# Hybrid trunk: state-space mixer, attention and two feed-forward layers

A Trainium2 kernel in Tile, and a series of changes to it. Each change is traced through the code, then its result is given.

The mixer runs four head groups of nine chunks of up to 116 tokens; between the parts of a chunk it pulls steps from the generator `work`, one weight block on one of the three token tiles `TT` per step. Rows of activations live in 28 `Q` slots, short temporaries in eight `U` slots, and matmul results in PSUM banks under the tags `mm`, `sm`, `lg` and `ex`. Gated rows of groups 0 to 2 are spilled to DRAM, their square sums go to `ms_d`, and `gate_factors` turns these into the factors `gr_d`. `out_proj` then multiplies high and low parts with the weights and adds into the rows `h`, after which feed-forward, attention and a second feed-forward follow. Dependencies through tiles are tracked automatically, while `manual_schedule` fixes the order on PE, DVE, Activation and Pool in the group loop and the remaining `work` steps of the mixer.

## The inputs

The reference program's inputs, by name, type and shape:

~~~text
x: float32 [1, 1024, 1024]
meta_tokens: float32 [16, 1024]
ssd_norm: float32 [1, 1024]
ssd_w_in: float32 [1, 1024, 5152]
ssd_conv_w: float32 [1, 4, 3072]
ssd_conv_b: float32 [1, 3072]
ssd_dt_bias: float32 [1, 32]
ssd_a_log: float32 [1, 32]
ssd_d_skip: float32 [1, 32]
ssd_gate_norm: float32 [1, 2048]
ssd_w_out: float32 [1, 2048, 1024]
kv_norm: float32 [1024]
w_kv: float32 [1024, 2048]
sb_norm: float32 [1, 1024]
sb_w_q: float32 [1, 1024, 1024]
sb_w_o: float32 [1, 1024, 1024]
ffn_norm: float32 [2, 1024]
ffn_w_up: float32 [2, 1024, 5632]
ffn_conv_w: float32 [2, 3, 5632]
ffn_conv_b: float32 [2, 5632]
ffn_w_down: float32 [2, 2816, 1024]
final_norm: float32 [1024]
~~~

## The kernel

This version passes the check below. Parts that the changes do not touch are left out, as marked.

~~~python
from contextlib import ExitStack
from itertools import chain, cycle
import concourse.bass as bass
import concourse.tile as tile
from concourse import mybir
from concourse._compat import with_exitstack
F32 = mybir.dt.float32
F32R = mybir.dt.float32r
AF = mybir.ActivationFunctionType
ALU = mybir.AluOpType
P = 128
D = 1024
KD = D // P
META = 16
SEQ = 1024
L = META + SEQ
EPS = 1e-6
CB = 116
CH = [(c * CB, min(CB, L - c * CB)) for c in range(9)]
TT = [(0, 348), (348, 348), (696, 344)]
TW = 352
QW = 1056
HALO = 4
NQ = 28
NFT = 12
HB = 2
FW = 264
class Tokens:
    def __init__(self, at, lead):
        self.at, self.lead = at, lead
        self.n = L - at
        self.half, self.tile = self.n // 2, self.n // 4
        self.wide = [(t, self.tile) for t in (0, self.tile)] if self.half > 512 else [(0, self.half)]
    def span(self, j):
        a = self.lead if j == 0 else 0
        return self.tile * j - a, self.tile + a
    def part(self, x):
        a = self.lead if x == 0 else 0
        return self.half * x - a, self.half + a
FFN = Tokens(0, 0), Tokens(META, HB)
GROUPS = 4
GH = 8
HEADS = GROUPS * GH
DI = 2048
ST = 128
FF = 2816
KF = FF // P
PAIRS = 8
SMB, LGB = 3, 2
NPOOL = 3
DT0 = 0
LAG = 2
NW = 8
SUMS = ((6, 1), (3, 6), (7, 6), (3, 5), (5, 7)), ((4, 7), (2, 1))
LPOOL = ((2, 2), (2, 4), (2, 6), (2, 7))
ORD = ((0, 0), (1, 0), (0, 1), (1, 1), (0, 2), (1, 2))
XB, SQD = 9, (1, 4, 7)
SCALE = 0.125
SHARES = (3,) + 7 * (2,) + (1,), 3 * (4, 3, 3), 3 * (4, 3, 3), (3,) + 7 * (2,) + (3,)
PIECE = 256
_PAR = {}
# ... lines 62 to 69 left out
NPAR = _n
# ... lines 71 to 79 left out
class Trunk:
    def __init__(self, ctx, tc, a):
        self.tc, self.nc, self.a = tc, tc.nc, a
        nc = self.nc
        self.cp = ctx.enter_context(tc.tile_pool(name="cp", bufs=1))
        self.qp = ctx.enter_context(tc.tile_pool(name="qp", bufs=NQ))
        self.tmps = ctx.enter_context(tc.tile_pool(name="up", bufs=8))
        self.wp = ctx.enter_context(tc.tile_pool(name="wp", bufs=3))
        self.mp = ctx.enter_context(tc.tile_pool(name="mp", bufs=2, space=bass.MemoryType.PSUM))
        self.sp = ctx.enter_context(tc.tile_pool(name="sp", bufs=SMB, space=bass.MemoryType.PSUM))
        self.dp = ctx.enter_context(tc.tile_pool(name="dp", bufs=1, space=bass.MemoryType.DRAM))
# ... lines 91 to 93 left out
    def nm(self, s):
        self.n += 1
        return f"{s}_{self.n}"
    def Q(self, s, dt=F32):
        return self.qp.tile([P, QW], dt, tag="Q", name=self.nm(s))
    def tmp(self, s):
        return self.tmps.tile([P, TW], F32, tag="U", name=self.nm(s))
    def mm(self, s="mm"):
        return self.mp.tile([P, 512], F32, tag="mm", name=self.nm(s))
    def sm(self, s="sm"):
        return self.sp.tile([P, 512], F32, tag="sm", name=self.nm(s))
    def lg(self, s="lg"):
        return self.sp.tile([P, 512], F32, tag="lg", name=self.nm(s), bufs=LGB)
    def ex(self, s="ex"):
        return self.sp.tile([P, 512], F32, tag="ex", name=self.nm(s), bufs=1)
    def small(self, s):
        return self.cp.tile([P, 4], F32, tag=s, name=self.nm(s), bufs=4)
    def par(self, name, i=0, w=1):
        o, _ = _PAR[name]
        return self.params[:, o + i : o + i + w]
    def consts(self):
        nc, cp = self.nc, self.cp
        self.params = cp.tile([P, NPAR], F32, tag="params", name="params")
        nc.gpsimd.dma_start(self.params, self.a["params"])
        self.ident = cp.tile([P, P], F32, tag="ident", name="ident")
# ... lines 119 to 121 left out
        self.one = cp.tile([P, 1], F32, tag="one", name="one")
        nc.vector.memset(self.one, 1.0)
        self.ones = cp.tile([P, P], F32, tag="ones", name="ones")
        nc.vector.memset(self.ones, 1.0)
        self.eps = cp.tile([P, 1], F32, tag="eps", name="eps")
        nc.vector.memset(self.eps, EPS)
        self.zero = cp.tile([P, HALO], F32, tag="zero", name="zero")
        nc.vector.memset(self.zero, 0.0)
        self.past = cp.tile([P, CB], F32, tag="past", name="past")
# ... lines 131 to 133 left out
    def load_w(self, src, n, gain=None, out=None):
        nc = self.nc
        w32 = self.wp.tile([P, 1024], F32, tag="w32", name=self.nm("w32"))
        nc.sync.dma_start(w32[:, :n], src)
        if gain is not None:
            v = w32[:, :n].rearrange("p (k c) -> p k c", k=KD)
            g = gain.unsqueeze(2).to_broadcast([P, KD, n // KD])
            pieces(nc.gpsimd, v, v, g, ALU.mult)
        wh, wl = out or [self.wp.tile([P, 1024], F32R, tag=t, name=self.nm(t)) for t in ("wh", "wl")]
        nc.scalar.activation(wh[:, :n], w32[:, :n], AF.Copy)
        pieces(nc.gpsimd, wl[:, :n], w32[:, :n], wh[:, :n].bitcast(F32), ALU.subtract)
        return wh, wl
    def mm3(self, out, wh, wl, uh, ul, first, last, joins=False):
        mm = self.nc.tensor.matmul
        mm(out, wh, uh, start=first, stop=False, skip_group_check=joins)
        mm(out, wh, ul, start=False, stop=False, skip_group_check=joins)
        mm(out, wl, uh, start=False, stop=last, skip_group_check=joins)
    def split(self, t, s, eng=None, tiles=TT):
        nc = self.nc
        hi, lo = self.Q(s + "h", F32R), self.Q(s + "l", F32R)
        for s0, n in tiles:
            c = slice(s0, s0 + n)
            nc.scalar.activation(hi[:, c], t[:, c], AF.Copy)
            (eng or nc.vector).tensor_tensor(lo[:, c], t[:, c], hi[:, c].bitcast(F32), op=ALU.subtract)
        return hi, lo
    def split_half(self, t, s):
        x, n = self.Q(s, F32R), t.shape[-1]
        hi, lo = x[:, :n], x[:, QW // 2 : QW // 2 + n]
        self.nc.scalar.activation(hi, t, AF.Copy)
        self.nc.vector.tensor_tensor(lo, t, hi.bitcast(F32), op=ALU.subtract)
        return hi, lo
    def ln_exp(self):
        self.tc.keep_in_program_order(self.nc.scalar.preload_act_table_set("natural_log_exp_and_others"))
# ... lines 167 to 212 left out
    def norm(self, h, j, u):
        s0, n = TT[j]
        if u is None:
            u = [(self.Q("uh", F32R), self.Q("ul", F32R)) for _ in range(KD)] + [self.rp.tile([P, QW], F32, tag="r", name=self.nm("r"))]
        rows = [h[k][:, s0 : s0 + n] for k in range(KD)]
        for k in range(KD):
            self.parts(rows[k], u[k], s0, n, None, self.nc.gpsimd if (j, k) in LPOOL else self.nc.vector)
        sums = self.square_sum(rows, n, D)
        factors = lambda: self.rstd(sums, n, D, u[KD][:, HALO + s0 : HALO + s0 + n], j == 0)
        if j < 2:
            factors()
        else:
            self.late_factors = factors
        return u
    def scaled_project(self, w, u, j, q=None, bank=None):
        s0, n = TT[j]
        ps = self.project(w, u, j, 0, bank=bank)
        q = self.tmp("q") if q is None else q
        self.nc.vector.tensor_tensor(q[:, :n], ps[:, :n], u[KD][:, HALO + s0 : HALO + s0 + n], op=ALU.mult)
        return q
# ... lines 233 to 241 left out
    def project(self, w, u, j, halo, m=P, kb=KD, bank=None):
# ... lines 243 to 248 left out
        return ps
    def conv(self, ps, out, n, taps, halo, wcol, bcol, between=lambda: None):
        nc = self.nc
        o = halo - taps + 1
# ... lines 253 to 256 left out
    def load_x(self, pool, mx):
        nc, a = self.nc, self.a
        H = HEADS
        ss = self.cp.tile([P, 9], F32, tag="ss0", name="ss0")
        nc.vector.memset(ss, 1.0)
        wdt = self.wp.tile([P, 1024], F32, tag="w32", name="wdt")
        self.ln_exp()
        d = self.dp.tile([KD, P, L], F32, tag="h0_d", name="h0_d")
        r9 = mx.tile([P, 3, 3], F32, tag="r9", name="r9")
        dt = self.ex("dtr")
        xs = []
        for c, (t0, n) in enumerate(CH):
            xt = pool.tile([P, D], F32, tag="x", name=self.nm("x"), bufs=XB)
# ... lines 270 to 283 left out
        def stream(j):
            s0, nn = TT[j]
            x3 = xs[3 * j : 3 * j + 3]
            for i in range(3):
                c = 3 * j + i
                n = CH[c][1]
                t = self.wp.tile([P, D], F32, tag="wl", name=self.nm("junk"))
# ... lines 291 to 324 left out
    def by_rows(self, eng, dst, src, n):
        m = n // 16 * 16
        for r in (slice(0, m), slice(m, n)):
            if r.start < r.stop:
                eng.dma_start(dst[r], src[r])
    def spill(self, rows, name):
        d = self.dp.tile([len(rows), P, L], F32, tag=name, name=name)
        for k, t in enumerate(rows):
            self.nc.gpsimd.dma_start(d[k], t[:, :L])
        return d
    def spill_tile(self, rows, d, s0, n):
        for k, t in enumerate(rows):
            self.nc.sync.dma_start(d[k, :, s0 : s0 + n], t[:, s0 : s0 + n])
    def fetch(self, src, s, t=None, front=0):
        t = self.Q(s) if t is None else t
        self.nc.sync.dma_start(t[:, front : front + L], src)
        if front:
            self.nc.gpsimd.tensor_copy(t[:, :front], self.zero[:, :front])
        return t
    def accumulate(self, h, f, s0, n, w, ks, front=0, bank=None, base=0):
        ps = (bank or (self.ex if f % 3 == 2 else self.mm))("acc")
        c, o = slice(s0 - base, s0 - base + n), slice(front + s0, front + s0 + n)
        for i, (hi, lo) in enumerate(ks):
            wh, wl = w(i, f)
            self.mm3(ps[:, :n], wh, wl, hi[:, c], lo[:, c], i == 0, i == len(ks) - 1)
        self.nc.vector.tensor_tensor(h[f][:, o], h[f][:, o], ps[:, :n], op=ALU.add)
    def dt_path(self, ps, r9, cp):
        nc, a = self.nc, self.a
        H, C = HEADS, 9 * HEADS
        heads = cp.tile([P, 2, H], F32, tag="heads", name="heads")
# ... lines 355 to 358 left out
        G = 3 * H
# ... lines 360 to 366 left out
        self.cols = cp.tile([P, 3, 9, H], F32, tag="cols", name="cols")
        R = slice(0, CB), slice(0, C)
# ... lines 369 to 394 left out
        self.cd = cp.tile([P, 9, H], F32, tag="cd", name="cd")
# ... lines 396 to 399 left out
        self.acs_d = self.dp.tile([9, H, CB], F32, tag="acs_d", name="acs_d")
        self.ea_d = self.dp.tile([9, H, CB], F32, tag="ea_d", name="ea_d")
# ... lines 402 to 412 left out
    def in_block(self, u, col, cv, out):
        nc = self.nc
        def tile(w, j):
            s0, n = TT[j]
            ps = self.project(w, u, j, HALO, bank=self.ex if j == 2 else None)
            t = out[0][:, s0 : s0 + n]
            self.conv(ps, t, n, 4, HALO, lambda i: self.par("ssd_conv_w", cv * 4 + i), self.par("ssd_conv_b", cv), self.settle)
            self.open.append(lambda: nc.scalar.activation(t, t, AF.Silu))
        return self.a["w_in"][col // P], tile
    def in_group(self, u, g, out):
# ... lines 423 to 425 left out
            def first(w, j):
                if j == 0:
                    row.append(self.Q("xbc"))
                    out.append(row[0])
                tile(w, j)
# ... lines 431 to 433 left out
    def gate_group(self, u, g, x, acc, later):
        nc = self.nc
        tt = nc.vector.tensor_tensor
        def block(q):
            def tile(w, j):
                s0, n = TT[j]
                ps = self.project(w, u, j, 0, bank=self.ex if j == 2 else None)
                z = self.tmp("z")
                nc.scalar.activation(z[:, :n], ps[:, :n], AF.Silu)
                self.settle()
                later(j, lambda: product(j, z))
            def product(j, z):
                s0, n = TT[j]
                xq = x[q][:, s0 : s0 + n]
                tt(xq, xq, z[:, :n], op=ALU.mult)
                self.open.append(lambda: square(j, z))
            def square(j, z):
                s0, n = TT[j]
                nc.scalar.activation(z[:, :n], x[q][:, s0 : s0 + n], AF.Square)
                if q == 0:
                    acc[j] = z
                elif q == 1:
                    nc.vector.scalar_tensor_tensor(acc[j][:, :n], acc[j][:, :n], EPS * (DI // GROUPS) / P, z[:, :n], op0=ALU.add, op1=ALU.add)
                else:
                    tt(acc[j][:, :n], acc[j][:, :n], z[:, :n], op=ALU.add)
            return self.a["w_in"][4 * g + q], tile
        return [block(q) for q in range(4)]
    def gate_norm(self, g, x, acc, j):
        s0, n = TT[j]
        if g < 3:
            ps, sums = self.sm("ms"), acc.pop(j)
            self.nc.tensor.matmul(ps[:, :n], self.ones, sums[:, :n], start=True, stop=True)
            self.nc.scalar.activation(sums[:1, :n], ps[:1, :n], AF.Copy)
            self.nc.sync.dma_start(self.ms_d[g : g + 1, s0 : s0 + n], sums[:1, :n])
            return
        r = self.rstd([acc.pop(j)], n, DI // GROUPS)
        for q in range(4):
            xq = x[q][:, s0 : s0 + n]
            self.nc.vector.scalar_tensor_tensor(xq, xq, self.par("gate_norm", 4 * g + q), r, op0=ALU.mult, op1=ALU.mult)
    def gate_factors(self):
        nc = self.nc
        m, k, width = 104, 10, DI // GROUPS
        gf = self.tmp("gf")
        s, y, b = (gf[:m, 3 * k * i : 3 * k * i + 3 * k] for i in range(3))
        view = lambda d: d.rearrange("g (p c) -> p g c", c=k)
        nc.sync.dma_start(s.rearrange("p (g c) -> p g c", c=k), view(self.ms_d))
        self.ln_exp()
        nc.scalar.activation(y, s, AF.Ln, scale=1.0 / width)
        nc.scalar.activation(y, y, AF.Exp, scale=-0.5)
        nc.vector.tensor_tensor(b, y, y, op=ALU.mult)
        nc.vector.scalar_tensor_tensor(b, b, -0.5 / width, s, op0=ALU.mult, op1=ALU.mult)
        nc.vector.scalar_tensor_tensor(y, b, 1.5, y, op0=ALU.add, op1=ALU.mult)
        nc.sync.dma_start(view(self.gr_d), y.rearrange("p (g c) -> p g c", c=k))
    def settle(self):
        todo, self.open = self.open, []
        for f in todo:
            f()
    def stream(self, blocks, w0=None):
        calls = {}
        todo = []
        for src, f in blocks:
            if isinstance(src, tuple):
                for j in range(3):
                    calls[3 * len(todo) + src[j]] = lambda f=f, j=j: f(j)
            else:
                todo.append((src, f))
# ... lines 500 to 513 left out
    def ssd_decays(self, g, ct, c, pool):
# ... lines 515 to 518 left out
        dk = pool.tile([P, 1024], F32, tag="D", name=self.nm("D"))
        dk = dk[:n, : GH * CB].rearrange("p (h l) -> p h l", h=GH)
        nc.sync.dma_start(dk, self.acs_d[c, h0 : h0 + GH].unsqueeze(0).to_broadcast([n, GH, CB]))
        dk = dk[:, :, :n]
        ce = None
        if c:
            ce = pool.tile([P, GH * CB], F32, tag="E", name=self.nm("E"), bufs=2)
            ce = ce.rearrange("p (h l) -> p h l", h=GH)
            nc.sync.dma_start(ce, self.ea_d[c, h0 : h0 + GH].unsqueeze(0).to_broadcast([P, GH, CB]))
            ce = ce[:, :, :n]
        yield dk, ce
        for i in range(GH):
            nc.vector.tensor_scalar(dk[:, i], dk[:, i], self.cols[:n, 1, cc, h0 + i : h0 + i + 1], 0.0, op0=ALU.subtract, op1=ALU.min)
        nc.scalar.activation(dk, dk, AF.Exp)
        yield
# ... lines 534 to 536 left out
    def ssd_front(self, g, x, bt, ct, c, dk, pool):
# ... lines 538 to 552 left out
        if c < 8:
            bk = pool.tile([P, P], F32, tag="bk", name=self.nm("bk"), bufs=2)
            nc.scalar.activation(bk[:n], pcb[:n, P : 2 * P], AF.Copy)
        cbm = pool.tile([P, CB], F32, tag="cbm", name=self.nm("cbm"), bufs=2)
        tt(cbm[:n, :n], pcb[:n, :n], self.past[:n, :n], op=ALU.mult)
        xdt = pool.tile([P, GH, 64], F32, tag="xdt", name=self.nm("xdt"), bufs=2)
        tt(xdt[:n], px, self.cols[:n, 0, cc, h0 : h0 + GH].unsqueeze(2).to_broadcast([n, GH, 64]), op=ALU.mult)
        tt(dk, dk, cbm[:n, :n].unsqueeze(1).to_broadcast([n, GH, n]), op=ALU.mult)
        if c < 8:
            xde = pool.tile([P, GH, 64], F32, tag="xde", name=self.nm("xde"), bufs=2)
            pieces(nc.gpsimd, xde[:n], xdt[:n], self.cols[:n, 2, cc, h0 : h0 + GH].unsqueeze(2).to_broadcast([n, GH, 64]), ALU.mult)
        return xdt, xde, bk
    def ssd_back(self, g, x, c, dk, ce, xdt, xde, bk, states, pool):
# ... lines 566 to 571 left out
        if c < 8:
            ps = self.lg("S")
            nc.tensor.matmul(ps, bk[:n], xde[:n].rearrange("p h d -> p (h d)"), start=True, stop=True)
            psv = ps.rearrange("p (h d) -> p h d", h=GH)
            if c == 0:
                new = pool.tile([P, GH, 64], F32, tag="state", name=self.nm("state"), bufs=2)
                nc.scalar.activation(new, psv, AF.Copy)
            else:
                nc.vector.tensor_tensor(new, new, psv, op=ALU.add)
# ... lines 581 to 587 left out
        for q in range(4):
            nc.vector.scalar_tensor_tensor(x[q][:, t0:e], x[q][:, t0:e], self.par("d_skip", 4 * g + q),
                                           py[:, q * CB : q * CB + n], op0=ALU.mult, op1=ALU.add)
        scaled = None
        if c < 7:
            scaled = pool.tile([P, GH, 64], F32, tag="state", name=self.nm("state"), bufs=2)
            cn = 3 * ((c + 1) % 3) + (c + 1) // 3
            pieces(nc.gpsimd, scaled, new, self.cd[:, cn, h0 : h0 + GH].unsqueeze(2).to_broadcast([P, GH, 64]), ALU.mult)
        return new, scaled
    def mixer(self, mx):
        with self.tc.tile_pool(name="start", bufs=3) as pool:
            hd, u, *dt = self.load_x(pool, mx)
            dt = self.dt_path(*dt, mx)
        with self.tc.tile_pool(name="ssd", bufs=3) as pool:
            yd, rows = [None] * 4, [[] for _ in range(4)]
            accs = [{} for _ in range(4)]
            done, waiting = [], []
            self.ms_d, self.gr_d = (self.dp.tile([3, L], F32, tag=t, name=t) for t in ("ms_d", "gr_d"))
            def later(j, f):
                if 3 * j + 2 < len(done):
                    f()
                else:
                    waiting.append((j, f))
            def gate(g):
                def norm(j):
                    if j == 0 and g < 3:
                        yd[g] = self.spill(rows[g][:4], f"y{g}_d")
                    self.gate_norm(g, rows[g], accs[g], j)
                return self.gate_group(u, g, rows[g], accs[g], later if g == 3 else lambda j, f: f()) + [((1, 2, 3), norm)]
            into = lambda g: self.in_group(u, g, rows[g])
            blocks = into(1) + gate(0) + into(2) + gate(1) + into(3) + gate(2) + gate(3)
            for n, _ in enumerate(self.stream(into(0))):
                if n % 3 == 2:
                    next(dt, None)
                if n == 14:
                    w0 = self.load_w(blocks[0][0], D)
            work = self.stream(blocks, w0)
            E = mybir.EngineType
            with self.tc.manual_schedule(engines={E.PE, E.DVE, E.Activation, E.Pool}):
                ahead = self.ssd_decays(0, rows[0][5], 0, pool)
                dk, ce = next(ahead)
                for g in range(GROUPS):
                    *x, bt, ct = rows[g]
                    share, given = SHARES[g], 0
                    state = None, None
                    for c in range(9):
                        if g == c == 0:
                            next(work)
                            given = 1
                        for _ in ahead:
                            pass
                        begun = False
                        ops = self.ssd_front(g, x, bt, ct, c, dk, pool)
                        now = dk, ce
                        for _ in range(sum(share[: c + 1]) - given):
                            next(work)
                            if not begun:
                                begun = True
                                nxt = (g, ct, c + 1) if c < 8 else (g + 1, rows[g + 1][5], 0) if g < 3 else None
                                ahead = self.ssd_decays(*nxt, pool) if nxt else iter([(None, None)])
                                dk, ce = next(ahead)
                            else:
                                next(ahead, None)
                            given += 1
                        state = self.ssd_back(g, x, c, *now, *ops, state, pool)
                        if g == 3:
                            done.append(c)
                            todo, waiting[:] = waiting[:], []
                            for w in todo:
                                later(*w)
                            if c == 7:
                                self.gate_factors()
                                y0 = self.fetch_y(yd[0])
                next(work)
                r = [self.tmp("r0") for _ in TT]
                for t, (s0, n) in zip(r, TT):
                    self.nc.sync.dma_start(t[:, :n], self.gr_d[0:1, s0 : s0 + n].to_broadcast([P, n]))
                y0 = y0, [self.Q("yh", F32R) for _ in y0]
                for j in range(3):
                    self.split_y(0, *y0, j, r[j])
                    next(work, None)
                for _ in work:
                    pass
        return hd, rows[3][:4], yd, list(zip(y0[1], y0[0]))
    def fetch_y(self, d):
        y = [self.Q("y", F32R) for _ in range(4)]
        for q in range(4):
            self.nc.sync.dma_start(y[q][:, :L].bitcast(F32), d[q])
        return y
    def split_y(self, g, y, hi, j, r):
        nc = self.nc
        s0, n = TT[j]
        for q in range(4):
            lo, h, t = y[q][:, s0 : s0 + n], hi[q][:, s0 : s0 + n], self.tmp("t")[:, :n]
            nc.vector.scalar_tensor_tensor(t, lo.bitcast(F32), self.par("gate_norm", 4 * g + q), r[:, :n], op0=ALU.mult, op1=ALU.mult)
            nc.scalar.activation(h, t, AF.Copy)
            nc.vector.tensor_tensor(lo, t, h.bitcast(F32), op=ALU.subtract)
    def out_proj(self, hd, y3, yd, ops, pool):
        a = self.a
        h = [None] * KD
        banks = cycle((self.mm, self.lg, self.ex, self.mm, self.lg))
        for g in range(3):
            if g:
                r = self.rp.tile([P, QW], F32, tag="r", name=self.nm("r"))
                self.nc.sync.dma_start(r[:, :L], self.gr_d[g : g + 1].to_broadcast([P, L]))
                y = self.fetch_y(yd[g])
                hi = [self.Q("yh", F32R) for _ in y]
                for j, (s0, n) in enumerate(TT):
                    self.split_y(g, y, hi, j, r[:, s0 : s0 + n])
                ops = list(zip(hi, y))
            for f in range(KD):
                w = self.load_w(a["w_out_f"][g, f], 4 * P)
                if g == 0:
                    h[f] = self.fetch(hd[f], "h", front=HB)
                for s0, n in TT:
                    self.accumulate(h, f, s0, n, lambda i, f: (w[0][:, i * P : i * P + P], w[1][:, i * P : i * P + P]), ops, HB, next(banks))
        half = lambda x: [self.split_half(y3[q][:, L // 2 * x : L // 2 * (x + 1)], "y") for q in range(4)]
        first = half(0)
        ws = [self.load_wd(a["w_out"][12 + i], i < 2) for i in range(4)]
        return self.enter_ffn(0, h, [(ws, lambda: first), (ws, lambda: half(1))], pool)
    def load_wd(self, src, row):
        return self.load_w(src, D, out=[self.Q("w", F32R) for _ in range(2)] if row else None)
    def enter_ffn(self, layer, h, last, pool):
        nc, g = self.nc, FFN[layer]
        FN, S = g.tile, g.half
        r = self.rp.tile([P, QW], F32, tag="r", name=self.nm("r"))
        if not g.lead:
            nc.gpsimd.tensor_copy(r[:, :HB], self.zero[:, :HB])
        d = self.dp.tile([KD, P, g.n], F32, tag=f"hm{layer}", name=f"hm{layer}")
        banks = cycle((self.mm, self.lg, self.ex, self.mm, self.lg))
        ms, made = {}, {}
        def operands(x):
            made[x] = last[x][0], last[x][1]()
        def tile(j, work):
            ws, ops = made[j // 2]
            ms[j] = self.sm("ms")
            for f in range(KD):
                self.accumulate(h, f, *g.span(j), lambda i, f: (ws[i][0][:, f * P : f * P + P], ws[i][1][:, f * P : f * P + P]), ops, HB, next(banks), g.part(j // 2)[0])
                self.square_row(ms[j], h, f, *g.span(j))
                next(work, None)
        def factors(j):
            s0, n = g.span(j)
            c = r[:, HB + s0 : HB + s0 + n]
            b, ps = self.tmp("y")[:, :n], ms.pop(j)[:, :n]
            if j % 2 == 0:
                self.ln_exp()
# ... lines 734 to 739 left out
        def rest():
            forms.append(form_tiles())
            yield from self.forms(layer, h, r, 1, forms[1], pool)
        def form_tiles():
            out = {}
            def own(i):
                hl = self.Q("bh", F32R), self.Q("bl", F32R)
                out[i] = [tuple(x[:, k * FW : k * FW + HB + FN] for x in hl) for k in range(KD // 2)]
            def wide():
                wide = [(self.Q("bh", F32R), self.Q("bl", F32R)) for _ in range(KD // 4)]
                for x in wide[1]:
                    nc.gpsimd.memset(x.bitcast(F32)[:, HB + 2 * FN : 2 * FW], 0.0)
                both = [tuple(x[:, k % 2 * 2 * FW : k % 2 * 2 * FW + HB + 2 * FN] for x in wide[k // 2]) for k in range(KD // 2)]
                out[1] = [tuple(x[:, : HB + FN] for x in hl) for hl in both]
                out[5] = [tuple(x[:, FN :] for x in hl) for hl in both]
                return both
            return out, own, wide
        def store(x):
            for k in range(KD):
                nc.sync.dma_start(d[k, :, S * x : S * (x + 1)], h[k][:, HB + S * x : HB + S * (x + 1)])
        w0 = self.up_weights(layer, 0, pool)
        ws0 = next(w0)
# ... lines 762 to 777 left out
    def square_row(self, ms, h, f, s0, n):
        q = self.tmp("sq")[:, :n]
        self.nc.scalar.activation(q, h[f][:, HB + s0 : HB + s0 + n], AF.Square)
        self.nc.tensor.matmul(ms[:, :n], self.ones, q, start=f == 0, stop=f == KD - 1, skip_group_check=True)
    def ft(self, pool, s="ft"):
        return pool.tile([P, FW], F32, tag="ft", name=self.nm(s), bufs=NFT)
    def forms(self, layer, h, r, t, tiles, pool):
        nc, gain, FN = self.nc, f"ffn_norm{layer}", FFN[layer].tile
        N, N2 = HB + FN, HB + 2 * FN
        K = range(KD // 2)
# ... lines 788 to 792 left out
        def product(ks):
            for k in ks:
                nc.vector.scalar_tensor_tensor(h[k][:, new], h[k][:, new], self.par(gain, k), r[:, new], op0=ALU.mult, op1=ALU.mult)
        def parts(hls, xs):
            for hl, x in zip(hls, xs):
                nc.scalar.activation(hl[0], x, AF.Copy)
                nc.vector.tensor_tensor(hl[1], x, hl[0].bitcast(F32), op=ALU.subtract)
        def form(i, xs):
            own(i)
            parts(out[i], xs)
        def minus(xs, ys, place=None):
            place = place or [self.ft(pool)[:, :N] for _ in K]
            for o, x, y in zip(place, xs, ys):
                nc.vector.tensor_tensor(o, x, y, op=ALU.subtract)
            return place
# ... lines 808 to 827 left out
    def up_weights(self, layer, b, pool):
        nc, a = self.nc, self.a
        H = D // 2
        tt = lambda out, x, y, op: pieces(nc.gpsimd, out, x, y, op)
        g, v = (self.wp.tile([P, 1024], F32, tag="w32", name=self.nm("w32")) for _ in range(2))
        nc.sync.dma_start(g, a["w_up"][layer, b])
        nc.sync.dma_start(v, a["w_up"][layer, KF + b])
        x, y = (pool.tile([P, QW], F32, tag="x32", name=self.nm("x32"), bufs=2) for _ in range(2))
        def parts(t, n, own):
            p, tags = (pool, ("fh", "fl")) if own else (self.wp, ("wh", "wl"))
            hi, lo = (p.tile([P, 1024], F32R, tag=tag, name=self.nm(tag)) for tag in tags)
            nc.scalar.activation(hi[:, :n], t, AF.Copy)
            tt(lo[:, :n], t, hi[:, :n].bitcast(F32), op=ALU.subtract)
            return hi, lo
# ... lines 842 to 851 left out
    def up(self, layer, w0, forms, rest, pool):
        nc = self.nc
        tt = nc.vector.tensor_tensor
        FN = FFN[layer].tile
        N = HB + FN
        cw, cb = f"ffn_conv_w{layer}", f"ffn_conv_b{layer}"
        d = self.dp.tile([KF, P, FFN[layer].n], F32, tag=f"g{layer}", name=f"g{layer}")
# ... lines 859 to 871 left out
            def done(g, v, j):
                self.last_up = tt(g[:, :FN], g[:, :FN], v[:, :FN], op=ALU.mult)
                nc.sync.dma_start(d[b, :, FN * j : FN * j + FN], g[:, :FN])
            def copy(ps):
                s = self.ft(pool)
                nc.scalar.activation(s[:, :N], ps[:, :N], AF.Copy)
                return s
# ... lines 879 to 914 left out
    def down(self, layer, gd, hd, pool, after, each=None):
        nc, a = self.nc, self.a
        FN, S, H = FFN[layer].tile, FFN[layer].half, D // 2
# ... lines 918 to 920 left out
        ADD, SUB = ALU.add, ALU.subtract
        half = lambda j: slice(S - S * j, 2 * S - S * j)
        def behind(ins, other, reason):
            nosync = mybir.DependencyInfo(mybir.DependencyClass.NoSync, mybir.DependencyReason.DATA)
            self.tc.add_manual_dep(ins.ins, other.ins.name, nosync, reason=reason)
        lows = []
        def behind_low(ins, n):
            if len(lows) >= n:
                behind(ins, lows[-n], "behind the low part in front")
        def pair(t, w):
            return t[:, : 2 * w].rearrange("p (q c) -> p q c", q=2)
        class Set:
            def __init__(me, s):
                me.k, me.b, me.w = 2 * s, {}, {}
                me.tags = iter([(pool, "fh"), (pool, "fl"), (pool, "fh"), (pool, "fl")] if s % 2 else [(self.wp, "w32"), (pool, "x32"), (self.wp, "w32"), (self.wp, "w32")])
            def load_g(me, i, j):
                me.b[i, j] = pair(self.Q("b"), QW // 2)[:, :, :S]
                nc.sync.dma_start(me.b[i, j], gd[NW * i + me.k : NW * i + me.k + 2, :, half(j)].rearrange("q p c -> p q c"))
            def load_w(me, j, i):
                p, tag = next(me.tags)
                t = p.tile([P, QW if tag == "x32" else 1024], F32, tag=tag, name=self.nm("w"))[:, :D]
                nc.sync.dma_start(t.rearrange("p (q c) -> p q c", q=2), a["w_down"][layer, NW * i + me.k : NW * i + me.k + 2, :, H * j : H * j + H].rearrange("q p c -> p q c"))
                me.w[j, i] = t
            def operands(me, i):
# ... lines 945 to 957 left out
                wh, wl = (self.wp.tile([P, 1024], F32R, tag=z, name=self.nm(z)) for z in ("wh", "wl"))
# ... lines 959 to 976 left out
        PRODUCTS = 1, 2, 7, 6, 5, 3, 4
        FIRST = ("g", 0, 0), ("w", 0, 0), ("g", 1, 0), ("w", 0, 1), ("g", 1, 1), ("g", 0, 1), ("w", 1, 0), ("w", 1, 1)
        NEXT = {5: FIRST[:2], 3: FIRST[2:4] + FIRST[6:7], 4: FIRST[4:6] + FIRST[7:]}
        rounds = [[Set(s) for s in (r, r + 1)] for r in range(0, NW // 2, 2)]
        def load(sets, what):
            for kind, i, j in what:
                for x in sets:
                    (x.load_g if kind == "g" else x.load_w)(i, j)
# ... lines 985 to 1003 left out
        def weights(b, hi, lo):
            w32 = self.wp.tile([P, 1024], F32, tag="w32", name=self.nm("w32"))
# ... lines 1006 to 1020 left out
        own = lambda: (pool.tile([P, 1024], F32R, tag=z, name=self.nm(z)) for z in ("fh", "fl"))
        common = lambda: (self.wp.tile([P, 1024], F32R, tag=z, name=self.nm(z)) for z in ("wh", "wl"))
# ... lines 1023 to 1031 left out
        for m in range(0, len(plan), 2):
# ... lines 1033 to 1043 left out
            for x in range(2):
# ... lines 1045 to 1047 left out
                if last and i == 4 and not x:
                    tokens(0)
                    weights(rows[1], *own())
                    weights(rows[2], *(pool.tile([P, QW], F32R, tag="x32", name=self.nm(z))[:, :D] for z in ("wh", "wl")))
# ... lines 1052 to 1087 left out
    def heads(self, u, p, pool):
        nc, a = self.nc, self.a
        class Pair:
            def __init__(me):
                me.w, me.qd, me.ps = {}, {}, {}
                me.late, me.old = [], []
            def load(me, kind):
# ... lines 1095 to 1100 left out
                w32 = self.wp.tile([P, 1024], F32, tag="w32", name=self.nm("w32"))
                nc.sync.dma_start(w32, src)
                if kind == "v":
                    me.v = pool.tile([P, 9, P], F32, tag="v", name=self.nm("v"), bufs=2)
                def scale():
                    v = w32.rearrange("p (k c) -> p k c", k=KD)
                    pieces(nc.gpsimd, v, v, self.par(gain, 0, KD).unsqueeze(2).to_broadcast([P, KD, P]), ALU.mult)
                def parts():
                    me.w[kind] = wh, wl = [self.wp.tile([P, 1024], F32R, tag=t, name=self.nm(t)) for t in ("wh", "wl")]
                    nc.scalar.activation(wh, w32, AF.Copy)
                    pieces(nc.gpsimd, wl, w32, wh.bitcast(F32), ALU.subtract)
                def some(k0):
                    if k0 == 0:
                        me.w[kind] = [self.wp.tile([P, 1024], F32R, tag=t, name=self.nm(t)) for t in ("wh", "wl")]
# ... lines 1115 to 1119 left out
                return [lambda: some(0), lambda: some(KD // 2)] if p else [scale, parts]
            def half(me, kind, j, h):
                s0, n = TT[j]
                if h == 0:
                    me.ps[kind, j] = self.mm("pj")
                ps = me.ps[kind, j]
                o, e = HALO + s0, HALO + s0 + n
                wh, wl = me.w[kind]
                for k in range(4 * h, 4 * h + 4):
                    self.mm3(ps[:, :n], wh[:, k * P : k * P + P], wl[:, k * P : k * P + P], u[k][0][:, o:e], u[k][1][:, o:e], k == 0, k == KD - 1)
                if h == 0:
                    return []
                del me.ps[kind, j]
                if kind == "q":
                    return [lambda: me.stack(j, ps)]
                t = self.tmp(kind)
                if kind == "k":
                    nc.vector.tensor_tensor(t[:, :n], ps[:, :n], u[KD][:, o:e], op=ALU.mult)
                    return [lambda: me.key(j, t)]
                nc.scalar.activation(t[:, :n], ps[:, :n], AF.Copy)
                me.late.append((j, t))
                return []
# ... lines 1142 to 1150 left out
            def stack(me, j, q):
                n = TT[j][1]
                out = []
                for a, own in enumerate((slice(0, 64), slice(64, P))):
                    t = self.Q("qs", F32R) if j else pool.tile([P, 2 * TW], F32R, tag="qs", name=self.nm("qs"), bufs=2)
# ... lines 1156 to 1176 left out
    def token_factors(self, r, pool):
        nc = self.nc
        self.rt = [pool.tile([P, 9], F32, tag=f"rt{x}", name=self.nm("rt"), bufs=1) for x in range(3)]
# ... lines 1180 to 1188 left out
    def weigh(self, i, jj, qd, ks, prev, pool):
# ... lines 1190 to 1195 left out
        for a in range(2):
            kp = pool.tile([P, TW], F32, tag="kp", name=self.nm("kp"), bufs=6)
            bt = pool.tile([P, TW], F32, tag="bt", name=self.nm("bt"), bufs=8)
# ... lines 1199 to 1241 left out
    def attention(self, u, pool):
        od = self.dp.tile([PAIRS, P, L], F32, tag="o_d", name="o_d")
# ... lines 1244 to 1298 left out
        return od
    def o_proj(self, hd, od, pool):
        a, g = self.a, FFN[1]
        h = [None] * KD
        first = PAIRS - 2
        at, n = g.at - g.lead, g.n + g.lead
        def fetch(src, s):
            t = self.Q(s)
            self.nc.sync.dma_start(t[:, :n], src[:, at:])
            return t
        def part(p, x):
            s0, m = g.part(x)
            t = self.Q("o")[:, :m]
            self.nc.sync.dma_start(t, od[p, :, g.at + s0 : g.at + s0 + m])
            return self.split_half(t, "o")
# ... lines 1314 to 1325 left out
    def finish(self, h, j):
        if j == 0:
            self.gfin = self.wp.tile([P, D], F32, tag="w32", name="gfin")
            self.nc.sync.dma_start(self.gfin, self.a["final_norm"].to_broadcast([P, D]))
        for i in {0: (0, 1), 1: (2,)}.get(j, ()):
            self.finish_tokens(h, [(t, P) for t in range(FFN[1].tile * i, FFN[1].tile * (i + 1), P)])
    def finish_tokens(self, h, chunks):
# ... lines 1333 to 1341 left out
        for i, (t0, m) in enumerate(chunks):
            y = self.Q("y")[:, :D]
            for b in range(2):
# ... lines 1345 to 1348 left out
                if b:
                    nc.scalar.activation(y[:m, w], p[:m], AF.Copy, scale=r[:m, i : i + 1])
                    pieces(nc.gpsimd, y[:m, w], y[:m, w], self.gfin[:m, w], ALU.mult)
                else:
                    nc.vector.scalar_tensor_tensor(y[:m, w], p[:m], r[:m, i : i + 1], self.gfin[:m, w], op0=ALU.mult, op1=ALU.mult)
            nc.sync.dma_start(self.a["out"][t0 : t0 + m, :], y)
    def finish_last(self):
        nc = self.nc
        FN = FFN[1].tile
        T0 = 3 * FN
        chunks = [(o, P) for o in range(0, FN, P)]
        ys, ps = [], []
        sums = []
        def block(h, f):
            t = h[f][:, T0 : T0 + FN]
            q = self.tmp("sq")
            nc.scalar.activation(q[:, :FN], t, AF.Square)
            if f in (0, KD - 1):
# ... lines 1367 to 1371 left out
            if f == 0:
                ys.extend(self.Q("y")[:, :D] for _ in chunks)
            for p, (o, m) in zip(ps, chunks):
                nc.tensor.transpose(p[:m, f % 4 * P : f % 4 * P + P], t[:, o : o + m], self.ident)
            done = {3: (0, 4), 5: (4, 6)}.get(f)
            if done:
                a, e = (x * P for x in done)
                for p, y in zip(ps, ys):
                    nc.vector.tensor_tensor(y[:, a:e], p[:, a % 512 : a % 512 + e - a], self.gfin[:, a:e], op=ALU.mult)
        def each(h, f):
# ... lines 1382 to 1385 left out
            block(h, f)
            pss = self.lg("fs")
            for i, (o, m) in enumerate(chunks):
                for x, acc in enumerate(sums):
                    nc.tensor.matmul(pss[:m, i : i + 1], acc[:, o : o + m], self.one, start=x == 0, stop=x == 1)
            r = self.token_rstd(self.small("fs"), P, len(chunks), y=self.small("ty"), src=pss)
            for i, (p, y, (o, m)) in enumerate(zip(ps, ys, chunks)):
                a, w, q = slice(0, 512), slice(512, 768), slice(768, 1024)
                nc.scalar.activation(y[:, a], y[:, a], AF.Copy, scale=r[:, i : i + 1])
                nc.vector.scalar_tensor_tensor(y[:, q], p[:, 256:], r[:, i : i + 1], self.gfin[:, q], op0=ALU.mult, op1=ALU.mult)
                nc.vector.tensor_scalar(y[:, w], y[:, w], r[:, i : i + 1], None, op0=ALU.mult)
                nc.sync.dma_start(self.a["out"][T0 + o : T0 + o + m, :], y)
        return each
    def run(self, ctx):
        tc = self.tc
        with tc.tile_pool(name="mx", bufs=1) as mx:
            hd, y3, yd, y0 = self.mixer(mx)
        self.rp = ctx.enter_context(tc.tile_pool(name="rp", bufs=1))
        with tc.tile_pool(name="ff0", bufs=2) as pool:
            d, *forms = self.out_proj(hd, y3, yd, y0, pool)
            g = self.up(0, *forms, pool)
            h1 = self.dp.tile([KD, P, L], F32, tag="h1_d", name="h1_d")
            def to_attention(h, j, u):
                if j == 1:
                    self.first_key = self.load_w(self.a["w_kv"][0], D, self.par("kv_norm", 0, KD))
                u = self.norm(h, j, u)
                self.spill_tile(h, h1, *TT[j])
                return u
            u = self.down(0, g, d, pool, to_attention)
        with tc.tile_pool(name="att", bufs=2) as pool:
            E = mybir.EngineType
            with tc.manual_schedule(engines={E.PE, E.DVE, E.Activation, E.Pool}):
                od = self.attention(u, pool)
        with tc.tile_pool(name="ff1", bufs=2) as pool:
            d, *forms = self.o_proj(h1, od, pool)
            g = self.up(1, *forms, pool)
            self.down(1, g, d, pool, lambda h, j, res: self.finish(h, j), self.finish_last())
@with_exitstack
def trunk_kernel(ctx: ExitStack, tc: tile.TileContext, a):
    Trunk(ctx, tc, a).run(ctx)
def _layout(i):
    import numpy as np
    def cols(v):
        return np.ascontiguousarray(v.reshape(-1, P).T)
    def conv(w):
        return np.ascontiguousarray(w.reshape(w.shape[0], -1, P).transpose(2, 1, 0)).reshape(P, -1)
    def blocks(w):
        k, f = w.shape
        return np.ascontiguousarray(w.reshape(k // P, P, f // P, P).transpose(2, 1, 0, 3)).reshape(f // P, P, -1)
# ... lines 1435 to 1460 left out
def kernel(**inputs):
# ... lines 1462 to 1466 left out
    a = {k: nc.dram_tensor(f"in_{k}", v.shape, mybir.dt.from_np(v.dtype), kind="ExternalInput").ap() for k, v in arrays.items()}
    a["out"] = nc.dram_tensor("out_0", (SEQ, D), F32, kind="ExternalOutput").ap()
# ... lines 1469 to 1473 left out
~~~

## The check

Each version is built for the chip and then run in the instruction-level simulator with its race detector on. The run must end, and the outputs must be finite and agree with the reference within bounds. A version can fail by a data race (a PSUM bank conflict among them), a semaphore race, a deadlock, NaN or inf, wrong values, a read of memory that it has not written, or a refusal by the build. The simulator fills memory that was never written with NaN and refuses most reads of bytes that still belong to an earlier tile. Tile gives a tile its slot at its first write; tiles of one tag take their slots in the order in which the code first writes them, while other ready work may be reordered; a deadlock over slots is found when the kernel is built.

## Change 1, to the kernel above

This one passes the check and is taken as given; some later changes start from it.

~~~diff
--- before.py
+++ after.py
@@ -473,8 +473,7 @@
     def gate_factors(self):
         nc = self.nc
         m, k, width = 104, 10, DI // GROUPS
-        gf = self.tmp("gf")
-        s, y, b = (gf[:m, 3 * k * i : 3 * k * i + 3 * k] for i in range(3))
+        s, y, b = (self.tmp("gf")[:m, : 3 * k] for _ in range(3))
         view = lambda d: d.rearrange("g (p c) -> p g c", c=k)
         nc.sync.dma_start(s.rearrange("p (g c) -> p g c", c=k), view(self.ms_d))
         self.ln_exp()
@@ -663,11 +662,8 @@
                 for t, (s0, n) in zip(r, TT):
                     self.nc.sync.dma_start(t[:, :n], self.gr_d[0:1, s0 : s0 + n].to_broadcast([P, n]))
                 y0 = y0, [self.Q("yh", F32R) for _ in y0]
-                for j in range(3):
+                for j, _ in enumerate(work):
                     self.split_y(0, *y0, j, r[j])
-                    next(work, None)
-                for _ in work:
-                    pass
         return hd, rows[3][:4], yd, list(zip(y0[1], y0[0]))
     def fetch_y(self, d):
         y = [self.Q("y", F32R) for _ in range(4)]
~~~

## Change 2, on top of change 1

~~~diff
--- before.py
+++ after.py
@@ -654,16 +654,16 @@
                             todo, waiting[:] = waiting[:], []
                             for w in todo:
                                 later(*w)
-                            if c == 7:
-                                self.gate_factors()
-                                y0 = self.fetch_y(yd[0])
                 next(work)
+                self.gate_factors()
+                y0 = self.fetch_y(yd[0])
                 r = [self.tmp("r0") for _ in TT]
                 for t, (s0, n) in zip(r, TT):
                     self.nc.sync.dma_start(t[:, :n], self.gr_d[0:1, s0 : s0 + n].to_broadcast([P, n]))
                 y0 = y0, [self.Q("yh", F32R) for _ in y0]
                 for j, _ in enumerate(work):
-                    self.split_y(0, *y0, j, r[j])
+                    if j < 3:
+                        self.split_y(0, *y0, j, r[j])
         return hd, rows[3][:4], yd, list(zip(y0[1], y0[0]))
     def fetch_y(self, d):
         y = [self.Q("y", F32R) for _ in range(4)]
~~~

The change moves `gate_factors` and `fetch_y(yd[0])` from chunk 7 to after the group loop and its `next(work)`, and calls `split_y` only for `j < 3`. Two things are to be checked: whether the `gf`, `r0`, `t` and remaining `accs[3]` tiles can all obtain `U` slots in order, and whether `work` still yields at least three times so every token tile is split.

`SHARES` sums to 18 + 30 + 30 + 20 = 98, so `next(work)` is step 99: `q` = 2, `j` = 2 of `gate(3)`. Its `self.settle()` runs the squares left in `self.open`. After it `acc[0]`, `acc[1]`, `acc[2]` and the new `z` hold four of eight `U` slots. `s`, `y` and `b` make seven, and their last accesses lie inside `gate_factors`. The `r0` loads read `gr_d`, which that function ends by writing; replacing the `gf` tiles, they make seven again. Step 100 takes the eighth for its `z`, and its `self.settle()` adds the preceding `z` into `acc[2]` and frees it. Each `t` uses that slot and returns it at its subtraction, so no first write waits for a later reader.

Six rows for each of groups 1 to 3 and four gate blocks for each of four groups are 34 blocks, or 102 steps. After 99, `q` = 3 remains with three, so `j` = 0, 1, 2 split 348 + 348 + 344 = 1040 columns. `r[j]` stays in range with or without the guard. `norm` of group 2 is keyed at 91 to 93, so `ms_d` is full before `gate_factors`.

Verdict: it passes the check.

Result: the version passed the check.

## Change 3, on top of change 2

~~~diff
--- before.py
+++ after.py
@@ -656,48 +656,28 @@
                                 later(*w)
                 next(work)
                 self.gate_factors()
-                y0 = self.fetch_y(yd[0])
-                r = [self.tmp("r0") for _ in TT]
-                for t, (s0, n) in zip(r, TT):
-                    self.nc.sync.dma_start(t[:, :n], self.gr_d[0:1, s0 : s0 + n].to_broadcast([P, n]))
-                y0 = y0, [self.Q("yh", F32R) for _ in y0]
-                for j, _ in enumerate(work):
-                    if j < 3:
-                        self.split_y(0, *y0, j, r[j])
-        return hd, rows[3][:4], yd, list(zip(y0[1], y0[0]))
-    def fetch_y(self, d):
-        y = [self.Q("y", F32R) for _ in range(4)]
-        for q in range(4):
-            self.nc.sync.dma_start(y[q][:, :L].bitcast(F32), d[q])
-        return y
-    def split_y(self, g, y, hi, j, r):
-        nc = self.nc
-        s0, n = TT[j]
-        for q in range(4):
-            lo, h, t = y[q][:, s0 : s0 + n], hi[q][:, s0 : s0 + n], self.tmp("t")[:, :n]
-            nc.vector.scalar_tensor_tensor(t, lo.bitcast(F32), self.par("gate_norm", 4 * g + q), r[:, :n], op0=ALU.mult, op1=ALU.mult)
-            nc.scalar.activation(h, t, AF.Copy)
-            nc.vector.tensor_tensor(lo, t, h.bitcast(F32), op=ALU.subtract)
-    def out_proj(self, hd, y3, yd, ops, pool):
+                for _ in work:
+                    pass
+        return hd, [r[:4] for r in rows], yd
+    def out_proj(self, hd, ys, yd, pool):
         a = self.a
         h = [None] * KD
-        banks = cycle((self.mm, self.lg, self.ex, self.mm, self.lg))
         for g in range(3):
-            if g:
-                r = self.rp.tile([P, QW], F32, tag="r", name=self.nm("r"))
-                self.nc.sync.dma_start(r[:, :L], self.gr_d[g : g + 1].to_broadcast([P, L]))
-                y = self.fetch_y(yd[g])
-                hi = [self.Q("yh", F32R) for _ in y]
-                for j, (s0, n) in enumerate(TT):
-                    self.split_y(g, y, hi, j, r[:, s0 : s0 + n])
-                ops = list(zip(hi, y))
+            r = self.rp.tile([P, QW], F32, tag="r", name=self.nm("r"))
+            self.nc.sync.dma_start(r[:, :L], self.gr_d[g : g + 1].to_broadcast([P, L]))
+            y = [ys[g][q] if yd[g] is None else self.fetch(yd[g][q], "y") for q in range(4)]
+            for s0, n in TT:
+                for q in range(4):
+                    c = slice(s0, s0 + n)
+                    self.nc.vector.scalar_tensor_tensor(y[q][:, c], y[q][:, c], self.par("gate_norm", 4 * g + q), r[:, c], op0=ALU.mult, op1=ALU.mult)
+            ops = [self.split(t, "y") for t in y]
             for f in range(KD):
                 w = self.load_w(a["w_out_f"][g, f], 4 * P)
                 if g == 0:
                     h[f] = self.fetch(hd[f], "h", front=HB)
                 for s0, n in TT:
-                    self.accumulate(h, f, s0, n, lambda i, f: (w[0][:, i * P : i * P + P], w[1][:, i * P : i * P + P]), ops, HB, next(banks))
-        half = lambda x: [self.split_half(y3[q][:, L // 2 * x : L // 2 * (x + 1)], "y") for q in range(4)]
+                    self.accumulate(h, f, s0, n, lambda i, f: (w[0][:, i * P : i * P + P], w[1][:, i * P : i * P + P]), ops, HB)
+        half = lambda x: [self.split_half(ys[3][q][:, L // 2 * x : L // 2 * (x + 1)], "y") for q in range(4)]
         first = half(0)
         ws = [self.load_wd(a["w_out"][12 + i], i < 2) for i in range(4)]
         return self.enter_ffn(0, h, [(ws, lambda: first), (ws, lambda: half(1))], pool)
@@ -1395,10 +1375,10 @@
     def run(self, ctx):
         tc = self.tc
         with tc.tile_pool(name="mx", bufs=1) as mx:
-            hd, y3, yd, y0 = self.mixer(mx)
+            hd, ys, yd = self.mixer(mx)
         self.rp = ctx.enter_context(tc.tile_pool(name="rp", bufs=1))
         with tc.tile_pool(name="ff0", bufs=2) as pool:
-            d, *forms = self.out_proj(hd, y3, yd, y0, pool)
+            d, *forms = self.out_proj(hd, ys, yd, pool)
             g = self.up(0, *forms, pool)
             h1 = self.dp.tile([KD, P, L], F32, tag="h1_d", name="h1_d")
             def to_attention(h, j, u):
~~~

The change removes `fetch_y` and `split_y`, and has `out_proj` fetch, scale and `split` groups 0 to 2, with `accumulate` choosing its default banks. Two things are to be checked: whether the `Q` tiles of `y`, `ops`, `h` and `ys[3]` obtain slots among 28 without a cyclic wait, and whether `yd[g]` and `gr_d` hold complete data for each group when fetched.

When `out_proj` starts, `work` is exhausted and `u` has no reader left. Rows of groups 0 to 2 were last read by `spill`, and a slot is released by a tile's accessors, not by the list `ys`. `ys[3]` holds four `Q` slots, `y` four and `ops` eight: 16. Once `y` is split, `h` brings the count to 20. For groups 1 and 2 the old `ops` end with `accumulate` at `f` = 7, which stands before the new `y` in the code, so in code order `ys[3]`, `h`, `y` and `ops` make at most 4 + 8 + 4 + 8 = 24 of 28. Every slot is returned by instructions that stand earlier in the code; the single `r` slot is returned by the scalings of the group that holds it, and each PSUM bank by its own add.

`norm` spills at `j == 0`, keyed behind all twelve gate steps of its group, so every product precedes the copy of `t[:, :L]`, and `fetch` reads the same `L` columns. The last `ms_d` piece of group 2 is keyed at 93, and 99 steps precede `gate_factors`. Its view has 104 × 10 = 1040 columns, so each `gr_d` row is complete before `r` is loaded.

Verdict: it passes the check.

Result: the version passed the check.

## Change 4, on top of change 1

~~~diff
--- before.py
+++ after.py
@@ -657,13 +657,13 @@
                             if c == 7:
                                 self.gate_factors()
                                 y0 = self.fetch_y(yd[0])
-                next(work)
                 r = [self.tmp("r0") for _ in TT]
                 for t, (s0, n) in zip(r, TT):
                     self.nc.sync.dma_start(t[:, :n], self.gr_d[0:1, s0 : s0 + n].to_broadcast([P, n]))
                 y0 = y0, [self.Q("yh", F32R) for _ in y0]
                 for j, _ in enumerate(work):
-                    self.split_y(0, *y0, j, r[j])
+                    if j < 3:
+                        self.split_y(0, *y0, j, r[j])
         return hd, rows[3][:4], yd, list(zip(y0[1], y0[0]))
     def fetch_y(self, d):
         y = [self.Q("y", F32R) for _ in range(4)]
~~~

The change drops the `next(work)` before the `r0` tiles are loaded, so the final loop takes that step too, and guards `split_y` with `j < 3`. Two things are to be checked: whether the `U` tiles `r0`, `z`, `t` and `accs[3]` obtain eight slots in first-write order without a cyclic wait, and whether the `yh` tiles find free `Q` slots when `split_y` first writes them.

The group loop takes 18 + 30 + 30 + 20 = 98 steps, so the next is `q` = 2, `j` = 2 of `gate(3)`. `later` runs a `j` = 2 product only when `3 * j + 2 < len(done)`, that is after chunk 8. Hence the `z` tiles of (`q`, `j`) = (0, 2) and (1, 2) are still unsquared, and so is (2, 1), whose square stands in `self.open`. With `acc[0]` and `acc[1]` that is five `U` slots. The `r0` tiles, now written first, take the other three.

The loop's first step issues `nc.scalar.activation(z[:, :n], ps[:, :n], AF.Silu)`, the first write of a ninth tile. The tiles of (2, 1) and (1, 2) return their slots after the squares in `self.settle()`, one line below; `manual_schedule` holds Activation to program order, so these stay behind the Silu. `r0` is read by `split_y`, issued after this step, and `acc` by `gate_norm`, later still. The Silu waits for a slot and every slot waits for the Silu.

`yh` would fit: 16 tiles of `u`, four of `x`, four `y` and four `yh` are 28. The build stops on `U`.

Verdict: it deadlocks.

Result: the version deadlocked.

~~~text
DeadlockException: Deadlock detected!
Tile r_959_7731 (needed by I-7732, InstDMACopy from kernel.py::688) is waiting for a slot of tag 'r' of pool 'rp' (bufs=1); all of that tag's slots are held by r_890_7277.
Tile z_809_6662 (needed by I-6663, InstActivation from kernel.py::442) is waiting for a slot of tag 'U' of pool 'up' (bufs=8); all of that tag's slots are held by r0_801_6627, r0_802_6628, r0_803_6629, z_741_6170, z_753_6267, z_758_6304, z_792_6533, z_799_6599.
Tile wh_849_6967 (needed by I-6969, InstActivation from kernel.py::143) is waiting for a slot of tag 'wh' of pool 'wp' (bufs=3); all of that tag's slots are held by wh_794_6539, wh_835_6863, wh_842_6915.
[cut]
~~~

## Change 5, on top of change 2

~~~diff
--- before.py
+++ after.py
@@ -473,7 +473,8 @@
     def gate_factors(self):
         nc = self.nc
         m, k, width = 104, 10, DI // GROUPS
-        s, y, b = (self.tmp("gf")[:m, : 3 * k] for _ in range(3))
+        gf = self.tmp("gf")
+        s, y, b = (gf[:m, 3 * k * i : 3 * k * i + 3 * k] for i in range(3))
         view = lambda d: d.rearrange("g (p c) -> p g c", c=k)
         nc.sync.dma_start(s.rearrange("p (g c) -> p g c", c=k), view(self.ms_d))
         self.ln_exp()
@@ -654,8 +655,8 @@
                             todo, waiting[:] = waiting[:], []
                             for w in todo:
                                 later(*w)
-                next(work)
-                self.gate_factors()
+                            if c == 7:
+                                self.gate_factors()
                 y0 = self.fetch_y(yd[0])
                 r = [self.tmp("r0") for _ in TT]
                 for t, (s0, n) in zip(r, TT):
~~~

The change returns `gate_factors` to chunk 7 with one `gf` tile, and removes the `next(work)` before `fetch_y`, leaving that step to the final loop. Two things are to be checked: whether the `r0` tiles, written before the remaining `work` steps, leave those steps and `split_y` enough `U` slots, and whether the `y` and `yh` tiles obtain `Q` slots while `u` is still read.

At the end of chunk 7 `gate_factors` needs one `U` slot beside four live `z` tiles and returns it by its own DMA. Chunk 8 then takes the group's last three steps, 96 to 98: (`q`, `j`) = (1, 2), (2, 0), (2, 1). After it, `acc[0]` and `acc[1]` are held, and `self.open` contains the squares of (2, 1), (0, 2) and (1, 2), because `later` released the `j` = 2 products only when `done` reached nine. Five slots are taken, and the three `r0` loads make eight.

The final loop starts with step 99, whose Silu first writes a new `z`. It finds no slot. The squares that would release (2, 1) and (1, 2) come from `self.settle()` behind that Silu on Activation, which `manual_schedule` keeps in program order. `split_y`, the only reader of `r0`, is called when the step has returned. The `acc` tiles last until `gate_norm`. Each holder waits for the Silu, and the Silu waits for a holder.

`Q` is no obstacle: `u` 16, `x` four, `y` four and `yh` four are exactly 28, with `bt` and `ct` finished. The version deadlocks on `U`.

Verdict: it deadlocks.

Result: the version deadlocked.

~~~text
DeadlockException: Deadlock detected!
Tile r_957_7729 (needed by I-7730, InstDMACopy from kernel.py::689) is waiting for a slot of tag 'r' of pool 'rp' (bufs=1); all of that tag's slots are held by r_888_7275.
Tile z_807_6660 (needed by I-6661, InstActivation from kernel.py::442) is waiting for a slot of tag 'U' of pool 'up' (bufs=8); all of that tag's slots are held by r0_799_6625, r0_800_6626, r0_801_6627, z_741_6170, z_753_6267, z_758_6304, z_786_6523, z_793_6589.
Tile wh_847_6965 (needed by I-6967, InstActivation from kernel.py::143) is waiting for a slot of tag 'wh' of pool 'wp' (bufs=3); all of that tag's slots are held by wh_788_6529, wh_833_6861, wh_840_6913.
[cut]
~~~

## Change 6, on top of change 2

~~~diff
--- before.py
+++ after.py
@@ -609,7 +609,7 @@
                     waiting.append((j, f))
             def gate(g):
                 def norm(j):
-                    if j == 0 and g < 3:
+                    if j == 0 and g < 2:
                         yd[g] = self.spill(rows[g][:4], f"y{g}_d")
                     self.gate_norm(g, rows[g], accs[g], j)
                 return self.gate_group(u, g, rows[g], accs[g], later if g == 3 else lambda j, f: f()) + [((1, 2, 3), norm)]
@@ -656,48 +656,28 @@
                                 later(*w)
                 next(work)
                 self.gate_factors()
-                y0 = self.fetch_y(yd[0])
-                r = [self.tmp("r0") for _ in TT]
-                for t, (s0, n) in zip(r, TT):
-                    self.nc.sync.dma_start(t[:, :n], self.gr_d[0:1, s0 : s0 + n].to_broadcast([P, n]))
-                y0 = y0, [self.Q("yh", F32R) for _ in y0]
-                for j, _ in enumerate(work):
-                    if j < 3:
-                        self.split_y(0, *y0, j, r[j])
-        return hd, rows[3][:4], yd, list(zip(y0[1], y0[0]))
-    def fetch_y(self, d):
-        y = [self.Q("y", F32R) for _ in range(4)]
-        for q in range(4):
-            self.nc.sync.dma_start(y[q][:, :L].bitcast(F32), d[q])
-        return y
-    def split_y(self, g, y, hi, j, r):
-        nc = self.nc
-        s0, n = TT[j]
-        for q in range(4):
-            lo, h, t = y[q][:, s0 : s0 + n], hi[q][:, s0 : s0 + n], self.tmp("t")[:, :n]
-            nc.vector.scalar_tensor_tensor(t, lo.bitcast(F32), self.par("gate_norm", 4 * g + q), r[:, :n], op0=ALU.mult, op1=ALU.mult)
-            nc.scalar.activation(h, t, AF.Copy)
-            nc.vector.tensor_tensor(lo, t, h.bitcast(F32), op=ALU.subtract)
-    def out_proj(self, hd, y3, yd, ops, pool):
+                for _ in work:
+                    pass
+        return hd, [r[:4] for r in rows], yd
+    def out_proj(self, hd, ys, yd, pool):
         a = self.a
         h = [None] * KD
-        banks = cycle((self.mm, self.lg, self.ex, self.mm, self.lg))
         for g in range(3):
-            if g:
-                r = self.rp.tile([P, QW], F32, tag="r", name=self.nm("r"))
-                self.nc.sync.dma_start(r[:, :L], self.gr_d[g : g + 1].to_broadcast([P, L]))
-                y = self.fetch_y(yd[g])
-                hi = [self.Q("yh", F32R) for _ in y]
-                for j, (s0, n) in enumerate(TT):
-                    self.split_y(g, y, hi, j, r[:, s0 : s0 + n])
-                ops = list(zip(hi, y))
+            r = self.rp.tile([P, QW], F32, tag="r", name=self.nm("r"))
+            self.nc.sync.dma_start(r[:, :L], self.gr_d[g : g + 1].to_broadcast([P, L]))
+            y = [ys[g][q] if yd[g] is None else self.fetch(yd[g][q], "y") for q in range(4)]
+            for s0, n in TT:
+                for q in range(4):
+                    c = slice(s0, s0 + n)
+                    self.nc.vector.scalar_tensor_tensor(y[q][:, c], y[q][:, c], self.par("gate_norm", 4 * g + q), r[:, c], op0=ALU.mult, op1=ALU.mult)
+            ops = [self.split(t, "y") for t in y]
             for f in range(KD):
                 w = self.load_w(a["w_out_f"][g, f], 4 * P)
                 if g == 0:
                     h[f] = self.fetch(hd[f], "h", front=HB)
                 for s0, n in TT:
-                    self.accumulate(h, f, s0, n, lambda i, f: (w[0][:, i * P : i * P + P], w[1][:, i * P : i * P + P]), ops, HB, next(banks))
-        half = lambda x: [self.split_half(y3[q][:, L // 2 * x : L // 2 * (x + 1)], "y") for q in range(4)]
+                    self.accumulate(h, f, s0, n, lambda i, f: (w[0][:, i * P : i * P + P], w[1][:, i * P : i * P + P]), ops, HB)
+        half = lambda x: [self.split_half(ys[3][q][:, L // 2 * x : L // 2 * (x + 1)], "y") for q in range(4)]
         first = half(0)
         ws = [self.load_wd(a["w_out"][12 + i], i < 2) for i in range(4)]
         return self.enter_ffn(0, h, [(ws, lambda: first), (ws, lambda: half(1))], pool)
@@ -1395,10 +1375,10 @@
     def run(self, ctx):
         tc = self.tc
         with tc.tile_pool(name="mx", bufs=1) as mx:
-            hd, y3, yd, y0 = self.mixer(mx)
+            hd, ys, yd = self.mixer(mx)
         self.rp = ctx.enter_context(tc.tile_pool(name="rp", bufs=1))
         with tc.tile_pool(name="ff0", bufs=2) as pool:
-            d, *forms = self.out_proj(hd, y3, yd, y0, pool)
+            d, *forms = self.out_proj(hd, ys, yd, pool)
             g = self.up(0, *forms, pool)
             h1 = self.dp.tile([KD, P, L], F32, tag="h1_d", name="h1_d")
             def to_attention(h, j, u):
~~~

The change stops spilling group 2, keeps its rows in SBUF, and has `out_proj` fetch or reuse, scale and `split` each group in place of `fetch_y` and `split_y`. Two things are to be checked: whether 28 `Q` slots hold `ys[2]`, `ys[3]`, `h`, `y` and `ops` without a cyclic wait, and whether `ys[2]` keeps its gated values until `out_proj` reads them.

In group 3's loop `u` holds 16 `Q` slots, `rows[3]` six and the four kept rows of group 2 four: 26 of 28. Earlier, while `rows[3]` fills, `u` and both groups' six rows make 28, since group 1 is still spilled under `g < 2` at key 61, before the third row of group 3. In `out_proj` `u` has no reader left. `ys[2]` and `ys[3]` hold eight, `h` eight, and group 1's `y` and `ops` add four and eight, so the bound is 28. The preceding `ops` end with accumulates that stand earlier in the code, and group 2 fetches nothing. No first write needs a slot that a later instruction frees.

The last mixer write to `rows[2]` is `tt(xq, xq, z[:, :n], op=ALU.mult)` in `gate(2)`, whose twelve steps precede `gate(3)`. `gate_norm` returns early for `g < 3`, before its scaling, so the rows stay gated but unscaled. `yd[2]` remains `None`, so `out_proj` takes `ys[2][q]`, scales it once with `gr_d[2]` over all 1040 columns and splits it. Rows and fetched tiles both start at column 0, so `split` and `accumulate` read matching columns.

Verdict: it passes the check.

Result: the version passed the check.

## Change 7, on top of change 1

~~~diff
--- before.py
+++ after.py
@@ -657,13 +657,13 @@
                             if c == 7:
                                 self.gate_factors()
                                 y0 = self.fetch_y(yd[0])
-                next(work)
                 r = [self.tmp("r0") for _ in TT]
                 for t, (s0, n) in zip(r, TT):
                     self.nc.sync.dma_start(t[:, :n], self.gr_d[0:1, s0 : s0 + n].to_broadcast([P, n]))
                 y0 = y0, [self.Q("yh", F32R) for _ in y0]
                 for j, _ in enumerate(work):
-                    self.split_y(0, *y0, j, r[j])
+                    if j < 3:
+                        self.split_y(0, *y0, j, r[j])
         return hd, rows[3][:4], yd, list(zip(y0[1], y0[0]))
     def fetch_y(self, d):
         y = [self.Q("y", F32R) for _ in range(4)]
@@ -674,10 +674,10 @@
         nc = self.nc
         s0, n = TT[j]
         for q in range(4):
-            lo, h, t = y[q][:, s0 : s0 + n], hi[q][:, s0 : s0 + n], self.tmp("t")[:, :n]
-            nc.vector.scalar_tensor_tensor(t, lo.bitcast(F32), self.par("gate_norm", 4 * g + q), r[:, :n], op0=ALU.mult, op1=ALU.mult)
-            nc.scalar.activation(h, t, AF.Copy)
-            nc.vector.tensor_tensor(lo, t, h.bitcast(F32), op=ALU.subtract)
+            t, h = y[q][:, s0 : s0 + n], hi[q][:, s0 : s0 + n]
+            nc.vector.scalar_tensor_tensor(t.bitcast(F32), t.bitcast(F32), self.par("gate_norm", 4 * g + q), r[:, :n], op0=ALU.mult, op1=ALU.mult)
+            nc.scalar.activation(h, t.bitcast(F32), AF.Copy)
+            nc.vector.tensor_tensor(t, t.bitcast(F32), h.bitcast(F32), op=ALU.subtract)
     def out_proj(self, hd, y3, yd, ops, pool):
         a = self.a
         h = [None] * KD
~~~

The change drops the `next(work)` before the `r0` loads, guards `split_y` with `j < 3`, and makes `split_y` scale and split within the `y` tile, without a `tmp`. Two things are to be checked: whether `r0`, `z`, `accs[3]` and the remaining `work` temporaries fit eight `U` slots without a cyclic wait, and whether the in-place `t` keeps the full scaled value until the subtraction.

`split_y` no longer takes a `tmp`, so the `U` users here are the `z` tiles and `r0`. After 98 steps the gate of group 3 stands before `q` = 2, `j` = 2. `acc[0]` and `acc[1]` are alive. The `z` tiles of (`q`, `j`) = (0, 2) and (1, 2) were held back until chunk 8 by `later`, and their squares stand in `self.open` with that of (2, 1). Five slots plus three `r0` tiles are all eight.

The loop asks `work` for the next step before any `split_y`. Its Silu first writes another `z` and must wait. Only the squares in the following `self.settle()` lead to the release of (2, 1) and (1, 2), and `manual_schedule` keeps them behind the Silu on Activation. `r0` ends with `split_y`, called after the step; `acc` ends with `gate_norm`. The wait closes on itself.

The in-place `t` keeps the full scaled value until the subtraction. The scaling writes full fp32 through `t.bitcast(F32)`, the copy makes `h` from it, and the subtraction reads each element of `t` as fp32 while overwriting the same element. The build is refused over `U`, before that code matters.

Verdict: it deadlocks.

Result: the version deadlocked.

~~~text
DeadlockException: Deadlock detected!
Tile r_935_7707 (needed by I-7708, InstDMACopy from kernel.py::688) is waiting for a slot of tag 'r' of pool 'rp' (bufs=1); all of that tag's slots are held by r_878_7265.
Tile z_809_6662 (needed by I-6663, InstActivation from kernel.py::442) is waiting for a slot of tag 'U' of pool 'up' (bufs=8); all of that tag's slots are held by r0_801_6627, r0_802_6628, r0_803_6629, z_741_6170, z_753_6267, z_758_6304, z_792_6533, z_799_6599.
Tile wh_837_6955 (needed by I-6957, InstActivation from kernel.py::143) is waiting for a slot of tag 'wh' of pool 'wp' (bufs=3); all of that tag's slots are held by wh_794_6539, wh_823_6851, wh_830_6903.
[cut]
~~~
